# A change to a kernel

A Trainium2 kernel in raw Bass. Each change is traced through the code before it is run; then its result is given, and at the end why.

## The inputs

From the reference program:

~~~python
D_MODEL = 1024
BATCH = 1
SEQ = 512
DEPTH = 1
GRID_W = 64
ATT_HEADS = 8
ATT_KV_HEADS = 2
ATT_HEAD_DIM = 64
ATT_WIDTH = ATT_HEADS * ATT_HEAD_DIM
ATT_KV_WIDTH = ATT_KV_HEADS * ATT_HEAD_DIM
Q_BLOCK = 128
ROPE_THETA = 10000.0
HG_HEADS = 4
HG_DK = 128
HG_DV = 128
HG_WIDTH_K = HG_HEADS * HG_DK
HG_WIDTH_V = HG_HEADS * HG_DV
HG_CHUNK = 64
N_BRANCH = 2
IN_SPLITS = (ATT_WIDTH, ATT_KV_WIDTH, ATT_KV_WIDTH,
             HG_WIDTH_K, HG_WIDTH_K, HG_WIDTH_K, HG_WIDTH_V, HG_WIDTH_V,
             N_BRANCH * D_MODEL)
IN_WIDTH = sum(IN_SPLITS)
PEER_HEADS = 8
PEER_NKEYS = 128
PEER_N_EXPERTS = PEER_NKEYS * PEER_NKEYS
PEER_DKEY = 256
PEER_TOPK = 16
PEER_TOKEN_BLOCK = 128
PLE_DIM = 256
EPS = 1e-6
DEPTH_2 = 2
MIX_A = D_MODEL // 2
RET_HEADS = 4
RET_HEAD_DIM = (D_MODEL - MIX_A) // RET_HEADS
RET_WIDTH = RET_HEADS * RET_HEAD_DIM
IN_COLS = 2 * MIX_A + 4 * RET_WIDTH
CONV_WIDTH = 31
RET_CHUNK = 128
ROPE_BASE = 10000.0
S5_GROUP = 16
S5_STATE = 64
def setup_inputs(seed=0):
    out = dict(first_inputs(seed))
    for name, value in second_inputs(seed + 1).items():
        if name != "x":
            out[name + "_2"] = value
    return out
def setup_inputs(seed=0):
    import zlib
    import numpy as np
    out = dict(_drawn_inputs(seed))
    spreads = {}
    factors = {'norm_mix': 3.305,
     'q_norm': 8.0,
     'k_norm': 8.0,
     'hg_lb_raw': 6.599,
     'hg_out_norm': 11.364,
     'norm_ffn': 20.522,
     'norm_ple': 200.0,
     'conv_b_2': 8.0,
     'cln_g_2': 48.471,
     'cln_b_2': 200.0,
     's5_lam_re_2': 200.0,
     'norm_g_2': 4.999,
     'ada_b_2': 3.746,
     's5_lam_im_2': 64.0,
     's5_log_step_2': 64.0,
     's5_b_re_2': 64.0,
     's5_b_im_2': 64.0,
     's5_c_re_2': 64.0,
     's5_c_im_2': 64.0,
     's5_d_2': 3.492,
     'w_glu_a_2': 3.038,
     'w_glu_b_2': 8.0}
    for name, (base, spread) in spreads.items():
        noise = np.random.default_rng([zlib.crc32(name.encode()), seed]).standard_normal(out[name].shape)
        drawn = base * np.exp(spread * noise) if base else spread * noise
        out[name] = jnp.asarray(drawn.astype(out[name].dtype))
    for name, factor in factors.items():
        out[name] = (out[name] * factor).astype(out[name].dtype)
    return out
~~~

## The kernel

This version passes the check below. Parts that the changes do not touch are left out, as marked.

~~~python
from contextlib import ExitStack
import numpy as np
import concourse.bass as bass
from concourse import mybir
F32 = mybir.dt.float32
U32 = mybir.dt.uint32
ALU = mybir.AluOpType
ACT = mybir.ActivationFunctionType
AX = mybir.AxisListType
P = 128
S = 512
D = 1024
KT = D // P
TT = S // P
EPS = 1e-6
AH, AKV, AD = 8, 2, 64
GH, GD = 4, 128
GC, GB = 64, 16
NCH, NBL = S // GC, GC // GB
PH, PK, PN, PX = 8, 16, 128, 128 * 128
RH = 4
MA = D // 2
CW = 31
FF = 4 * D
SG, SC, SP = 64, 16, 64
ST = 8
SN = S // ST
SB = 4
# ... lines 29 to 45 left out
CONST_AT = {}
# ... lines 47 to 62 left out
    rot = np.zeros((P, P))
# ... lines 64 to 71 left out
    t["cos_ret"], t["sin_ret"] = (np.tile(f(ang), (2, 1)) for f in (np.cos, np.sin))
    rot = np.zeros((P, P))
# ... lines 74 to 103 left out
    return np.ascontiguousarray(out, dtype=np.float32)
# ... lines 105 to 107 left out
class Steps:
    def __init__(self, eng, sem):
        self.eng, self.sem, self.base, self.n = eng, sem, 0, 0
    def mark(self, ins):
        self.n += 1
        ins.then_inc(self.sem, 1)
    def wait(self, lag=0):
        self.eng.wait_ge(self.sem, self.base + (self.n - lag))
    def __call__(self, ins):
        self.mark(ins)
        self.wait()
    def enter(self, i, per):
        self.start, self.per = self.base + self.n, per
        self.base, self.n = i * per + self.start, 0
    def leave(self, count):
        assert self.n == self.per, (self.n, self.per)
        self.base, self.n = self.start + count * self.per, 0
# ... lines 125 to 127 left out
    def const(self, name):
        at, n = CONST_AT[name]
        return self.dram["consts"][:, at:at + n]
    def col(self, name, at=0, n=None):
        a, k = COL_AT[name]
        return self.cols[:, a + at:a + at + (k - at if n is None else n)]
# ... lines 134 to 137 left out
        self.sems, self.core = [], core
# ... lines 139 to 148 left out
    def sb(self, name, shape, dt=F32):
        return self.ctx.enter_context(self.nc.sbuf_tensor(name + self.tag, shape, dt))
    def ps(self, name, shape):
        return self.ctx.enter_context(self.nc.psum_tensor(name + self.tag, shape, F32))
    def sem(self, name):
        self.sems.append(self.nc.alloc_semaphore(name + self.tag))
        return self.sems[-1]
    def block(self):
        return self.ctx.enter_context(self.nc.Block())
def load_stage(core):
    with Stage(core) as st:
        landed = st.sem("landed")
        block = st.block()
# ... lines 162 to 173 left out
        self.core, self.part, R = core, part, self.RING
        self.c = st.sb("c_row", [P, D])
        self.ring = st.sb("ada_ring", [P, R, self.PER, D])
        self.c_landed, self.silu, self.multiplied, self.added = (st.sem(n) for n in ("c_landed", "silu", "ada_multiplied", "added"))
        self.landed = [st.sem(f"ada_landed{s}") for s in range(R)]
        self.loads = 12 * KT // self.PARTS // self.PER
    def gpsimd(self, pool):
        at = self.part * self.loads * P
# ... lines 182 to 195 left out
        mod = self.core.mod
# ... lines 197 to 210 left out
        scale = mod[:, :].rearrange("p (n c k) -> p n c k", c=3, k=KT)[:, :, 1, :]
# ... lines 212 to 216 left out
def linear(core, w, kt, width, chunks, src, evac, token_major=False, engine="scalar", after=None, beside=None):
# ... lines 218 to 220 left out
        ring = st.sb("ring", [P, 2, kt * width])
        acc = st.ps("acc", [P, 2, 4, 512])
        landed = [st.sem("landed0"), st.sem("landed1")]
        some = min(2, kt)
        part_landed = [st.sem(f"part_landed{i}") for i in range(kt // some)]
        multiplied, slot_free = st.sem("multiplied"), st.sem("slot_free")
        side = beside(core, st) if beside else None
        block = st.block()
# ... lines 229 to 276 left out
            def _(dve):
                with dve.Fori(0, chunks // 2) as i:
                    for s in range(2):
                        dve.wait_ge(slot_free, i * 2 + 1 + s)
                        after(dve, i * 2 + s)
# ... lines 282 to 286 left out
            def _(act):
                if side:
                    side.scalar(act)
                take_out(act)
        else:
            @block.vector
            def _(dve):
                take_out(dve)
def tiles_to(dst, per, func=None, scale=1.0):
    def evac(act, c, j, bank):
        out = dst[:, bass.ds(c * per + j, 1), :].rearrange("p a s -> p (a s)")
        return act.activation(out, bank, func or ACT.Copy, scale=scale)
    return evac
def tokens_to(dst, width):
    def evac(act, c, j, bank):
        return act.activation(dst[:, j, bass.ds(c * width, width)], bank, ACT.Copy)
    return evac
def add_to_x(core, per, gate=None, gate_at=0):
    def evac(dve, c, j, bank):
        x = core.xT[:, bass.ds(c * per + j, 1), :].rearrange("p a s -> p (a s)")
        if gate is None:
            return dve.tensor_tensor(x, bank, x, ALU.add)
        return dve.scalar_tensor_tensor(x, bank, gate[:, bass.ds(c * per + j + gate_at, 1)], x,
                                        ALU.mult, ALU.add)
    return evac
def norm(core, gain, bias=None, out=None):
# ... lines 313 to 315 left out
        sq = st.sb("sq", [P, KT, S])
        rstd = st.sb("rstd", [P, S])
        ms = st.ps("ms", [P, S])
        squared, squared2, summed, v_step, rooted, scaled, scaled2 = (st.sem(n) for n in (
            "squared", "squared2", "summed", "v_step", "rooted", "scaled", "scaled2"))
        block = st.block()
# ... lines 322 to 338 left out
        def _(pe):
            for n in range(KT):
                k = n // 2 + HALF * (n % 2)
                pe.wait_ge(squared2 if n % 2 else squared, n // 2 + 1)
                last = pe.matmul(ms[:, :], core.mats["ones"][:, :], sq[:, k, :], start=(n == 0), stop=(n == KT - 1))
            last.then_inc(summed, 1)
# ... lines 345 to 357 left out
        def _(pool):
            pool.wait_ge(v_step, 2)
            for k in range(MINE, KT):
                pool.tensor_tensor(out[:, k, :], core.xT[:, k, :], rstd[:, :], ALU.mult).then_inc(scaled2, 1)
# ... lines 362 to 364 left out
        cs = st.sb("cs", [P, 2, S])
        kr = st.sb("kr", [P, S])
        qr = st.sb("qr", [P, S])
        sq, xn, a1, a2, rstd = (st.sb(n, [P, S]) for n in ("sq", "xn", "a1", "a2", "rstd"))
# ... lines 369 to 371 left out
        sc = st.ps("sc", [P, 4, S])
        pt = st.ps("pt", [P, 2, S])
        po = st.ps("po", [P, 2, S])
        pn, pr = po[:, 0, :], po[:, 1, :]
        landed, squared, summed, v_step, rooted, normed, turned, rotated = (
            st.sem(n) for n in ("landed", "squared", "summed", "v_step", "rooted", "normed", "turned", "rotated"))
        st_unit = st.sem("unit_step")
        scored, maxed, expd, scaled, transposed, copied, mixed, out_done = (
            st.sem(n) for n in ("scored", "maxed", "expd", "scaled", "transposed", "copied", "mixed", "out_done"))
        block = st.block()
        @block.sync
        def _(sp):
            sp.dma_start(cs[:, 0, :], core.const("cos_att")).then_inc(landed, 16)
            sp.dma_start(cs[:, 1, :], core.const("sin_att")).then_inc(landed, 16)
# ... lines 386 to 422 left out
                def mix(a):
                    pe.wait_ge(copied, j * 8 + (4 * a + 4))
                    for b in range(TT):
                        last = pe.matmul(po[64 * a:64 * a + 64, a, :], v[:, b, 64 * a:64 * a + 64],
                                         probT[:, b, a, :], start=(b == 0), stop=(b == TT - 1))
                    last.then_inc(mixed, 1)
# ... lines 429 to 496 left out
        v_step, maxed, expd, sig, kept, gated = (st.sem(x) for x in ("v_step", "maxed", "expd", "sig", "kept", "gated"))
        block = st.block()
# ... lines 499 to 539 left out
        at = st.sb("at", [P, 2, TT, GC])
        state = st.sb("state", [P, 2, P])
        sq, rstd, on = (st.sb(n, [P, S]) for n in ("sq", "rstd", "on"))
# ... lines 543 to 545 left out
        po = st.ps("po", [P, 2, 512])
# ... lines 547 to 551 left out
        block = st.block()
        ident = core.mats["ident"]
        @block.sync
        def _(sp):
            sp.dma_start(reset[:, :, :], core.const("reset").rearrange("p (d s) -> p d s", d=2)).then_inc(landed, 16)
            sp.dma_start(causal[:, :, :, :], core.const("causal").rearrange("p (d t c) -> p d t c", d=2, t=TT)).then_inc(landed, 16)
# ... lines 558 to 691 left out
        v_step = st.sem("v_step")
        block = st.block()
        @block.vector
        def _(dve):
            step = Steps(dve, v_step)
            step(dve.tensor_tensor(y_att[:, :, :], y_att[:, :, :], gates[:, 0:KT, :], ALU.mult))
            step(dve.tensor_tensor(y_hg[:, :, :], y_hg[:, :, :], gates[:, KT:2 * KT, :], ALU.mult))
            dve.tensor_tensor(m[:, :, :], y_att[:, :, :], y_hg[:, :, :], ALU.add)
# ... lines 700 to 735 left out
def peer_scores(core, qT, h_tm, scores):
    with Stage(core) as st:
# ... lines 738 to 740 left out
        landed, transposed, copied, scored, taken = (st.sem(n) for n in ("landed", "transposed", "copied", "scored", "taken"))
        block = st.block()
        @block.sync
        def _(sp):
            sp.dma_start(keys[:, :, :], core.dram["sub_keys"].rearrange("p (h n) -> p h n", n=PN)).then_inc(landed, 16)
# ... lines 746 to 770 left out
        def _(act):
            for n in range(2 * TT):
                act.wait_ge(transposed, n + 1)
                act.activation(h_tm[:, n // 2, (n % 2) * 512:(n % 2 + 1) * 512], pt[:, n % 4, :], ACT.Copy).then_inc(copied, 1)
        @block.vector
        def _(dve):
            for n in range(4 * TT):
                dve.wait_ge(scored, n + 1)
                dve.tensor_copy(scores[:, 2 * n:2 * n + 2, :, :],
                                pq[:, n % 4, :].rearrange("p (h q n) -> p h q n", q=2, n=PN)).then_inc(taken, 1)
            dve.memset(scores[:, UNITS:UNITS + 1, :, :], 0.0)
def peer_experts(core, h_tm, scores, y_tm):
    G = PK // 2
    with Stage(core) as st:
        iota = st.sb("iota", [P, PK])
        sc, rest = st.sb("sc", [P, 2, PN]), st.sb("rest", [P, 2, PN])
# ... lines 787 to 791 left out
        part = st.sb("part", [P, 2, PK], U32)
# ... lines 793 to 802 left out
        po = st.ps("po", [P, D])
# ... lines 804 to 809 left out
        block = st.block()
        @block.sync
        def _(sp):
            sp.dma_start(iota[:, :], core.const("iota16")).then_inc(landed, 16)
# ... lines 814 to 899 left out
        def _(act):
# ... lines 901 to 904 left out
            with act.Fori(0, TT) as t:
                with act.Fori(0, PH // 2) as hh:
                    for par in range(2):
                        unit = t * PH + hh * 2 + par
                        for g in range(2):
# ... lines 910 to 912 left out
                            for s in range(G):
                                act.wait_ge(v_free, unit * PK + (G * g + s + 1))
                                act.activation(diag[:, g, s, :], core.mats["ident"][:, :], ACT.Copy,
                                               scale=wt[:, g, s:s + 1]).then_inc(diag_ready, 1)
# ... lines 917 to 943 left out
        block = st.block()
        @block.tensor
        def _(pe):
            for k in range(KT):
                for t in range(TT):
                    last = pe.transpose(pt[:, k, t * P:(t + 1) * P], y_tm[:, t, k * P:(k + 1) * P], core.mats["ident"][:, :])
                last.then_inc(transposed, 1)
        @block.vector
        def _(dve):
            for k in range(KT):
                dve.wait_ge(transposed, k + 1)
                dve.tensor_tensor(core.xT[:, k, :], pt[:, k, :], core.xT[:, k, :], ALU.add)
# ... lines 956 to 968 left out
def ple(core):
    norm(core, core.col("norm_ple"))
    with Stage(core) as st:
        pT = st.sb("pT", [P, 2, S])
        gate = st.sb("gate", [P, KT, S])
        proj = st.sb("proj", [P, KT, S])
        with Stage(core) as st2:
            landed = st2.sem("landed")
            block = st2.block()
            @block.sync
            def _(sp):
                sp.dma_start(pT[:, :, :], core.dram["pT"].rearrange("p (k s) -> p k s", k=2)).then_inc(landed, 16)
                sp.wait_ge(landed, 16)
        linear(core, core.dram["w_ple_gate"], KT, 512, 2, core.hT, tiles_to(gate, 4, ACT.Sigmoid))
        linear(core, core.dram["w_ple_proj"], 2, 512, 2, pT, tiles_to(proj, 4))
        with Stage(core) as st2:
            v_step = st2.sem("v_step")
            block = st2.block()
            @block.vector
            def _(dve):
                step = Steps(dve, v_step)
                step(dve.tensor_tensor(gate[:, :, :], gate[:, :, :], proj[:, :, :], ALU.mult))
                dve.tensor_tensor(core.xT[:, :, :], core.xT[:, :, :], gate[:, :, :], ALU.add)
def modulated_norm(core, which):
    norm(core, core.gain[:, which * KT:(which + 1) * KT], bias=core.mod[:, 3 * KT * which:3 * KT * which + KT])
def gate_col(which):
    return 3 * KT * which + 2 * KT
def feed_forward(core, layer, beside=None):
# ... lines 997 to 1004 left out
def deep_linear(core, w, src, gate, gate_at, beside=None):
    slices = FF // D
    with Stage(core) as st:
        ring = st.sb("ring", [P, 2, KT * 512])
        acc = st.ps("acc", [P, 4, S])
        landed = [st.sem("landed0"), st.sem("landed1")]
        part_landed = [st.sem(f"part_landed{i}") for i in range(KT // 2)]
        multiplied, added = st.sem("multiplied"), st.sem("added")
        load, scalar, vector = beside(core, st) if beside else (None, None, None)
        block = st.block()
# ... lines 1015 to 1018 left out
        def _(sp):
            for i, sem in enumerate(part_landed):
                part = slice(i * 1024, (i + 1) * 1024)
                sp.dma_start(ring[:, 0, part], w[0:P, part]).then_inc(sem, 16)
            sp.dma_start(ring[:, 1, :], w[P:2 * P, :]).then_inc(landed[1], 16)
            with sp.Fori(1, slices) as i:
                for s in range(2):
                    sp.wait_ge(multiplied, i * 2 - 1 + s)
                    sp.dma_start(ring[:, s, :], w[bass.ds((i * 2 + s) * P, P), :]).then_inc(landed[s], 16)
        @block.tensor
        def _(pe):
# ... lines 1030 to 1037 left out
            for i, sem in enumerate(part_landed):
# ... lines 1039 to 1043 left out
            for half in range(2):
                if half:
                    pe.wait_ge(landed[0], 32)
                    pe.wait_ge(added, 1)
                    multiply(0)
                for n in range(1, slices):
                    pe.wait_ge(landed[n % 2], half * 32 + (n // 2 + n % 2) * 16)
                    multiply(n)
        @block.vector
        def _(dve):
            if beside:
                vector(dve)
            take = add_to_x(core, 4, gate, gate_at)
            with dve.Fori(0, 2) as half:
                dve.wait_ge(multiplied, half * 4 + 4)
# ... lines 1059 to 1210 stand in the diff
        v = st.sb("v", [P, TT, RH * P])
# ... lines 1212 to 1225 stand in the diff
PI_SAFE = 3.1415925
TURN_HI = 6.28125
TURN_MID = float(np.float32(TWO_PI - TURN_HI))
TURN_LO = TWO_PI - TURN_HI - TURN_MID
def reduced(dve, step, x, turns, exact=True):
    step(dve.tensor_scalar(turns, x, 1.0 / TWO_PI, ROUND, ALU.mult, ALU.add))
    step(dve.tensor_scalar(turns, turns, ROUND, None, ALU.subtract))
    for part in (TURN_HI, TURN_MID, TURN_LO) if exact else (TURN_HI, TURN_MID):
        step(dve.scalar_tensor_tensor(x, turns, -part, x, ALU.mult, ALU.add))
def angles(dve, step, sin_of, cos_of):
# ... lines 1236 to 1238 left out
    step(dve.tensor_scalar(cos_of, cos_of, -1.0, np.pi / 2, ALU.mult, ALU.add))
def s5_powers(core, st, p):
    N = 2 * SG
# ... lines 1242 to 1246 left out
    cs = st.sb("cs", [P, 2, N])
# ... lines 1248 to 1250 left out
    landed, v_step, ready, done = (st.sem(n) for n in ("k_landed", "powers_step", "powers_ready", "powers_done"))
    li = core.col("s5_li")
    def load(pool):
        pool.dma_start(sign[:, :], core.const("sign")).then_inc(landed, 16)
        for i, name in enumerate(("power_b", "power_c")):
            pool.dma_start(k[:, i, :, :], core.const(name).rearrange("p (n t) -> p n t", t=ST)).then_inc(landed, 16)
    def scalar(act):
        act.activation(dt[:, :], core.col("s5_step"), ACT.Exp).then_inc(done, 1)
# ... lines 1259 to 1261 left out
        act.activation(cs[:, :, :], cs[:, :, :], ACT.Sin).then_inc(done, 1)
# ... lines 1263 to 1269 left out
        step = Steps(dve, v_step)
# ... lines 1271 to 1324 left out
def s5_to_chunks(core, h2, u):
    with Stage(core) as st:
        p1 = st.ps("p1", [P, 4, 512])
        p2 = st.ps("p2", [P, 4, 512])
        turned, copied, turned2, copied2 = (st.sem(n) for n in ("turned", "copied", "turned2", "copied2"))
        block = st.block()
        ident = core.mats["ident"]
        @block.tensor
        def _(pe):
            for n in range(2 * ST):
                t, half = divmod(n, 2)
                if n >= 4:
                    pe.wait_ge(copied, n - 3)
                for k in range(4):
                    last = pe.transpose(p1[0:SN, n % 4, k * P:(k + 1) * P], core.hT[:, half * 4 + k, t::ST], ident[:, :])
                last.then_inc(turned, 1)
            pe.wait_ge(copied, 2 * ST)
# ... lines 1342 to 1348 left out
        def _(act):
            for n in range(2 * ST):
                t, half = divmod(n, 2)
                act.wait_ge(turned, n + 1)
                act.activation(h2[0:SN, half * 32:(half + 1) * 32, t * SC:(t + 1) * SC],
                               p1[0:SN, n % 4, :].rearrange("p (g c) -> p g c", c=SC), ACT.Copy).then_inc(copied, 1)
            for n in range(SG // 8):
                act.wait_ge(turned2, n + 1)
                act.activation(u[:, n * 8:(n + 1) * 8, :], p2[:, n % 4, :].rearrange("p (g c) -> p g c", c=SN),
                               ACT.Copy).then_inc(copied2, 1)
def s5_scan(core, h2, u, pb, pc, r8, th8):
    GDN = 2 * SB
    ROUNDS = SG // SB
    TAPS = 2 * ST - 1
    N = SB * SN
    with Stage(core) as st:
# ... lines 1365 to 1374 left out
        th, turns, cosT, sinT, decay = (st.sb(n, [P, GDN, SN]) for n in ("th", "turns", "cosT", "sinT", "decay"))
        tp = st.sb("tp", [P, GDN, TAPS, SC])
        x1 = st.sb("x1", [P, 2, SB * (SB + 1) * SC])
        taps = st.sb("taps", [SB * SC, TAPS * SC])
# ... lines 1379 to 1394 left out
        landed = [st.sem(f"landed{par}") for par in range(2)]
        block = st.block()
# ... lines 1397 to 1508 left out
        def _(act):
            def prepare(n, par, first=False):
# ... lines 1511 to 1514 left out
                act.activation(x1[:, :, :].rearrange("p d (g c) -> p d g c", c=(SB + 1) * SC)[:, :, :, 0:SC],
                               bc[:, par, 2, :, :].rearrange("p (d g) c -> p d g c", d=2), ACT.Copy,
                               scale=sign[:, 1:2]).then_inc(x1_made, 1)
# ... lines 1518 to 1532 left out
                act.activation(cosT[:, :, :], turns[:, :, :], ACT.Sin, scale=-1.0, bias=quarter[:, 0:1]).then_inc(sined, 1)
            act.wait_ge(fixed, 80)
            act.wait_ge(v_step, 4)
            prepare_all(act, prepare)
        @block.tensor
        def _(pe):
            ident = core.mats["ident"]
            def turn(n):
                pe.wait_ge(powers, n * 2 + 2)
                for half in range(2):
                    t0 = 0 if half == 0 else ST - 1
                    for q in range(SB):
                        last = pe.transpose(pA[:, half, q * P:(q + 1) * P], tp[:, half * SB + q, t0:t0 + ST, :], ident[:, :])
                    last.then_inc(w1_turned, 1)
# ... lines 1547 to 1597 left out
def s5_from_chunks(core, z, zT):
    with Stage(core) as st:
        zt = st.sb("zt", [SN, ST, D])
        pt = st.ps("pt", [P, 4, 512])
        turned, copied, activated = (st.sem(n) for n in ("turned", "copied", "activated"))
        block = st.block()
        @block.scalar
        def _(act):
            for t in range(ST):
                act.activation(zt[0:SN, t, :].rearrange("p (g c) -> p g c", c=SC), z[0:SN, :, t * SC:(t + 1) * SC],
                               ACT.Gelu_apprx_tanh).then_inc(activated, 1)
        @block.tensor
        def _(pe):
            pe.wait_ge(activated, ST)
            for k in range(KT):
                if k >= 4:
                    pe.wait_ge(copied, k - 3)
# ... lines 1615 to 1617 left out
                last.then_inc(turned, 1)
        @block.vector
        def _(dve):
            for k in range(KT):
                dve.wait_ge(turned, k + 1)
                dve.tensor_copy(zT[:, k, :].rearrange("p (c t) -> p t c", t=ST),
                                pt[:, k % 4, :].rearrange("p (t c) -> p t c", c=SN)).then_inc(copied, 1)
def second_mixer1(core, p):
# ... lines 1626 to 1633 left out
    with Stage(core) as st:
        gate = st.sb("gate", [P, KT, S])
# ... lines 1636 to 1638 left out
        with Stage(core) as st2:
            v_step = st2.sem("v_step")
            block = st2.block()
            @block.vector
            def _(dve):
                step = Steps(dve, v_step)
                step(dve.tensor_tensor(gate[:, :, :], gate[:, :, :], lin[:, :, :], ALU.mult))
                at = gate_col(2)
                for k in range(KT):
                    dve.scalar_tensor_tensor(core.xT[:, k, :], gate[:, k, :], core.mod[:, at + k:at + k + 1],
                                             core.xT[:, k, :], ALU.mult, ALU.add)
def feed_forward_and_s5(core):
    with Stage(core) as st:
        p = Powers(st)
        feed_forward(core, 0, lambda core, st: s5_powers(core, st, p))
        second_mixer1(core, p)
def final_norm(core):
    norm(core, core.col("norm_f"), out=core.xT)
def lay_out_more(f, d):
    d["w_peer"] = by_chunks(f["peer_wq"][0], 512)
    d["sub_keys"] = f["peer_subkeys"][0].reshape(2 * PH, PN, P).transpose(2, 0, 1).reshape(P, -1)
    d["peer_u"], d["peer_v"] = f["peer_u"][0], f["peer_v"][0]
    d["pT"] = by_chunks(f["p"][0, 0].T, S)
    d["w_ple_gate"] = by_chunks(f["ple_gate"][0], 512)
    d["w_ple_proj"] = by_chunks(f["ple_proj"][0], 512)
# ... lines 1664 to 1674 stand in the diff
        w = f["w_fc2_2"][i].reshape(FF // D, D, 2, 512)
        d[f"w_fc2_{i}"] = np.concatenate([by_chunks(w[k, :, n], 512) for n in range(2) for k in range(FF // D)])
    d["w_glu_a"], d["w_glu_b"] = (by_chunks(f[n][0], 512) for n in ("w_glu_a_2", "w_glu_b_2"))
    d["s5_d"] = f["s5_d_2"]
    b = [f[n][0].transpose(2, 0, 1, 3) for n in ("s5_b_re_2", "s5_b_im_2")]
    c = [f[n][0].transpose(3, 0, 1, 2) for n in ("s5_c_re_2", "s5_c_im_2")]
    four = np.stack([np.concatenate(p, 0) for p in (b, b[::-1], c, c[::-1])], 1)
    d["s5_bc"] = (four.reshape(P, 4, 2, SG // SB, SB, SC).transpose(3, 0, 1, 2, 4, 5).reshape(SG // SB * P, -1))
def build(nc, dram, out):
    core = Core(nc, dram)
    with ExitStack() as ctx:
        def sb(name, shape):
            return ctx.enter_context(nc.sbuf_tensor(name, shape, F32))
        core.xT = sb("xT", [P, KT, S])
        core.hT = sb("hT", [P, KT, S])
        core.cols = sb("cols", [P, N_COLS])
        core.mats = {n: sb(n, [P, P]) for n in ("ident", "ones", "ones64", "rot_att")}
        core.mod, core.gain = sb("mod", [P, 12 * KT]), sb("gain", [P, 4 * KT])
# ... lines 1693 to 1695 left out
        with Stage(core) as st:
# ... lines 1697 to 1699 left out
            def _(sp):
                sp.dma_start(out.rearrange("p (k s) -> p k s", k=KT), core.xT[:, :, :]).then_inc(written, 16)
                sp.wait_ge(written, 16)
def by_chunks(w, width):
    k, n = w.shape
    return np.ascontiguousarray(
        w.reshape(k // P, P, n // width, width).transpose(2, 1, 0, 3).reshape(-1, k // P * width))
def columns(v):
    return v.reshape(-1, P).T
def lay_out(a):
# ... lines 1710 to 1713 left out
    part = [w_in[:, o[i]:o[i + 1]] for i in range(9)]
    pair = np.arange(AH).reshape(2, 4).T.reshape(-1)
# ... lines 1716 to 1753 left out
~~~

## The check

Each version is built for the chip and then run in the instruction-level simulator with its race detector on. The run must end, and the outputs must be finite and agree with the reference within bounds. A version can fail by a data race, a semaphore race, a deadlock, NaN or inf, wrong values, a read of memory that it has not written, or a refusal by the build. The simulator fills memory that was never written with NaN and refuses most reads of bytes that still belong to an earlier tile.

## Change 1, to the kernel above

~~~diff
--- before.py
+++ after.py
@@ -1059,152 +1059,13 @@
                 for j in range(4):
                     last = take(dve, half, j, acc[:, j, :])
                 last.then_inc(added, 1)
-def conv_and_retention(core, apad, gate, qk, v, conv, o):
-    pad = CW // 2
-    with Stage(core) as st:
-        cs = st.sb("cs", [P, 2, S])
-        rot = st.sb("rot", [P, P])
-        turned_ = st.sb("turned_", [P, 8, S])
-        decay = st.sb("decay", [P, RH, TT, S])
-        w = st.sb("w", [P, 4, S])
-        pr = st.ps("pr", [P, 2, S])
-        sc = st.ps("sc", [P, 2, S])
-        po = st.ps("po", [P, 2, S])
-        landed, v_step, turned, copied, p_step, scored, taken, weighted, mixed, out_done = (st.sem(n) for n in (
-            "landed", "v_step", "turned", "copied", "p_step", "scored", "taken", "weighted", "mixed", "out_done"))
-        block = st.block()
-        @block.sync
-        def _(sp):
-            for dst, name in ((rot[:, :], "rot_ret"), (cs[:, 0, :], "cos_ret"), (cs[:, 1, :], "sin_ret")):
-                sp.dma_start(dst, core.const(name)).then_inc(landed, 16)
-            sp.dma_start(decay[:, :, :, :], core.const("decay").rearrange("p (h t s) -> p h t s", h=RH, t=TT)).then_inc(landed, 16)
-        @block.vector
-        def _(dve):
-            step = Steps(dve, v_step)
-            a = apad[:, :, pad:pad + S]
-            step.mark(dve.memset(apad[:, :, 0:pad], 0.0))
-            step.mark(dve.memset(apad[:, :, pad + S:], 0.0))
-            step(dve.tensor_tensor(a, a, gate[:, :, :], ALU.mult))
-            taps = core.col("conv_w").rearrange("p (j w) -> p j w", w=CW)
-            for j in range(4):
-                step.mark(dve.tensor_scalar(conv[:, j, :], apad[:, j, 0:S], taps[:, j, 0:1],
-                                            core.col("conv_b", j, 1), ALU.mult, ALU.add))
-            with dve.Fori(1, CW) as tap:
-                step.enter(tap - 1, 4)
-                for j in range(4):
-                    step.wait(lag=3)
-                    step.mark(dve.scalar_tensor_tensor(
-                        conv[:, j, :], apad[:, j, bass.ds(tap, S)], taps[:, j, bass.ds(tap, 1)], conv[:, j, :],
-                        ALU.mult, ALU.add))
-                step.leave(CW - 1)
-        @block.tensor
-        def _(pe):
-            pe.wait_ge(landed, 64)
-            for i in range(8):
-                if i >= 2:
-                    pe.wait_ge(copied, i - 1)
-                pe.matmul(pr[:, i % 2, :], rot[:, :], qk[:, i, :], start=True, stop=True).then_inc(turned, 1)
-            pe.wait_ge(p_step, 3)
-            for u in range(RH * TT + 2):
-                if u < RH * TT:
-                    h, m = divmod(u, TT)
-                    if u >= 2:
-                        pe.wait_ge(taken, u - 1)
-                    pe.matmul(sc[:, u % 2, :], qk[:, 4 + h, m * P:(m + 1) * P], qk[:, h, :],
-                              start=True, stop=True).then_inc(scored, 1)
-                if u >= 2:
-                    h, m = divmod(u - 2, TT)
-                    pe.wait_ge(weighted, u - 1)
-                    if m == 0 and h >= 2:
-                        pe.wait_ge(out_done, h - 1)
-                    pe.matmul(po[:, h % 2, :], v[:, m, h * P:(h + 1) * P], w[:, m, :], start=(m == 0),
-                              stop=(m == TT - 1)).then_inc(mixed, 1)
-        @block.scalar
-        def _(act):
-            for i in range(8):
-                act.wait_ge(turned, i + 1)
-                act.activation(turned_[:, i, :], pr[:, i % 2, :], ACT.Copy).then_inc(copied, 1)
-            for u in range(RH * TT + 4):
-                if u < RH * TT:
-                    act.wait_ge(scored, u + 1)
-                    if u >= 4:
-                        act.wait_ge(mixed, u - 3)
-                    act.activation(w[:, u % 4, :], sc[:, u % 2, :], ACT.Copy, scale=P ** -0.5).then_inc(taken, 1)
-                if u >= 7 and u % TT == 3:
-                    h = u // TT - 1
-                    act.wait_ge(mixed, TT * (h + 1))
-                    act.activation(o[:, h, :], po[:, h % 2, :], ACT.Copy).then_inc(out_done, 1)
-        @block.gpsimd
-        def _(pool):
-            step = Steps(pool, p_step)
-            pool.wait_ge(landed, 64)
-            pool.wait_ge(copied, 8)
-            step.mark(pool.tensor_tensor(qk[:, :, :], qk[:, :, :], cs[:, 0, :].unsqueeze(1).to_broadcast([P, 8, S]), ALU.mult))
-            step(pool.tensor_tensor(turned_[:, :, :], turned_[:, :, :], cs[:, 1, :].unsqueeze(1).to_broadcast([P, 8, S]), ALU.mult))
-            step(pool.tensor_tensor(qk[:, :, :], qk[:, :, :], turned_[:, :, :], ALU.add))
-            for u in range(RH * TT):
-                h, m = divmod(u, TT)
-                pool.wait_ge(taken, u + 1)
-                pool.tensor_tensor(w[:, m, :], w[:, m, :], decay[:, h, m, :], ALU.mult).then_inc(weighted, 1)
-def conv_and_retention_norms(core, conv, o, gate, cat):
-    with Stage(core) as st:
-        sq = st.sb("sq", [P, 8, S])
-        mu = st.sb("mu", [P, S])
-        rstd = st.sb("rstd", [P, S])
-        rh = st.sb("rh", [P, RH, S])
-        pm = st.ps("pm", [P, 2, S])
-        ph = st.ps("ph", [P, RH, S])
-        v_step, squared, summed, rooted = (st.sem(n) for n in ("v_step", "squared", "summed", "rooted"))
-        block = st.block()
-        ones = core.mats["ones"]
-        @block.tensor
-        def _(pe):
-            for j in range(4):
-                last = pe.matmul(pm[:, 0, :], ones[:, :], conv[:, j, :], start=(j == 0), stop=(j == 3))
-            last.then_inc(summed, 1)
-            pe.wait_ge(squared, 1)
-            for h in range(RH):
-                last = pe.matmul(ph[:, h, :], ones[:, :], sq[:, 4 + h, :], start=True, stop=True)
-            last.then_inc(summed, 1)
-            pe.wait_ge(squared, 2)
-            for j in range(4):
-                last = pe.matmul(pm[:, 1, :], ones[:, :], sq[:, j, :], start=(j == 0), stop=(j == 3))
-            last.then_inc(summed, 1)
-        @block.scalar
-        def _(act):
-            act.activation(sq[:, 4:8, :], o[:, :, :], ACT.Square).then_inc(squared, 1)
-            act.wait_ge(v_step, 2)
-            act.activation(sq[:, 0:4, :], conv[:, :, :], ACT.Square).then_inc(squared, 1)
-            act.wait_ge(v_step, 3)
-            act.activation(rh[:, :, :], rh[:, :, :], ACT.Sqrt).then_inc(rooted, 1)
-            act.wait_ge(v_step, 4)
-            act.activation(rstd[:, :], rstd[:, :], ACT.Sqrt).then_inc(rooted, 1)
-            act.wait_ge(v_step, 5 + 1 + 2 + 4)
-            for j in range(4):
-                act.activation(cat[:, j, :], conv[:, j, :], ACT.Silu, bias=core.col("cln_b", j, 1))
-        @block.vector
-        def _(dve):
-            step = Steps(dve, v_step)
-            dve.wait_ge(summed, 1)
-            step(dve.tensor_scalar(mu[:, :], pm[:, 0, :], 1.0 / MA, None, ALU.mult))
-            step(dve.tensor_tensor(conv[:, :, :], conv[:, :, :], mu[:, :].unsqueeze(1).to_broadcast([P, 4, S]), ALU.subtract))
-            dve.wait_ge(summed, 2)
-            step(dve.tensor_scalar(rh[:, :, :], ph[:, :, :], 1.0 / P, EPS, ALU.mult, ALU.add))
-            dve.wait_ge(summed, 3)
-            step(dve.tensor_scalar(rstd[:, :], pm[:, 1, :], 1.0 / MA, EPS, ALU.mult, ALU.add))
-            dve.wait_ge(rooted, 1)
-            step(dve.reciprocal(rh[:, :, :], rh[:, :, :]))
-            step(dve.tensor_tensor(o[:, :, :], o[:, :, :], rh[:, :, :], ALU.mult))
-            step(dve.tensor_tensor(cat[:, 4:8, :], o[:, :, :], gate[:, :, :], ALU.mult))
-            dve.wait_ge(rooted, 2)
-            step(dve.reciprocal(rstd[:, :], rstd[:, :]))
-            for j in range(4):
-                step.mark(dve.scalar_tensor_tensor(conv[:, j, :], conv[:, j, :], core.col("cln_g", j, 1), rstd[:, :],
-                                                   ALU.mult, ALU.mult))
+CONV_STEPS = 2 + 2 * (2 + 2 * CW)
 def second_mixer0(core):
     modulated_norm(core, 0)
+    pad = CW // 2
     d = core.dram
     with Stage(core) as st:
+        ring = st.sb("ring", [P, 2, KT * 512])
         apad = st.sb("apad", [P, 4, S + CW - 1])
         agate = st.sb("agate", [P, 4, S])
         qk = st.sb("qk", [P, 8, S])
@@ -1212,14 +1073,283 @@
         g = st.sb("g", [P, 4, S])
         conv = st.sb("conv", [P, 4, S])
         o = st.sb("o", [P, RH, S])
-        linear(core, d["w2_val"], KT, 256, 2, core.hT, tiles_to(apad[:, :, CW // 2:CW // 2 + S], 2))
-        linear(core, d["w2_gate"], KT, 256, 2, core.hT, tiles_to(agate, 2, ACT.Sigmoid))
-        linear(core, d["w2_qk"], KT, 512, 2, core.hT, tiles_to(qk, 4))
-        linear(core, d["w2_v"], KT, 256, 2, core.hT, tokens_to(v, 256), token_major=True)
-        linear(core, d["w2_g"], KT, 256, 2, core.hT, tiles_to(g, 2, ACT.Silu))
-        conv_and_retention(core, apad, agate, qk, v, conv, o)
-        conv_and_retention_norms(core, conv, o, g, core.hT)
-    linear(core, d["w2_out"], KT, 512, 2, core.hT, add_to_x(core, 4, core.mod, gate_col(0)), engine="vector")
+        cs = st.sb("cs", [P, 2, S])
+        rot = st.sb("rot", [P, P])
+        decay = st.sb("decay", [P, RH, TT, S])
+        w = st.sb("w", [P, 4, S])
+        r1, r2 = st.sb("r1", [P, 2, S]), st.sb("r2", [P, 2, S])
+        sq = st.sb("sq", [P, 4, S])
+        mu, rstd, rh = (st.sb(n, [P, S]) for n in ("mu", "rstd", "rh"))
+        acc = st.ps("acc", [P, 3, S])
+        pr = st.ps("pr", [P, 2, S])
+        po = st.ps("po", [P, 2, S])
+        pstat = st.ps("pstat", [P, S])
+        part_landed = [st.sem(f"part_landed{i}") for i in range(4)]
+        w_landed = [st.sem(f"w_landed{s}") for s in range(2)]
+        (tables, made, taken, added, v_step, turned, turn_free, roped, weighted, mixed, summed, stat_free, centred,
+         squared, rooted, a_done, r_done) = (st.sem(n) for n in (
+             "tables", "made", "taken", "added", "v_step", "turned", "turn_free", "roped", "weighted", "mixed", "summed",
+             "stat_free", "centred", "squared", "rooted", "a_done", "r_done"))
+        block = st.block()
+        ones = core.mats["ones"]
+        chunks = [d["w2_va"][i * P:(i + 1) * P, :] for i in range(2)]
+        chunks += [d["w2_qk"][i * P:(i + 1) * P, :] for i in range(2)]
+        chunks += [d["w2_v"][:, :], d["w2_g"][:, :]]
+        chunks += [d["w2_out"][i * P:(i + 1) * P, :] for i in range(2)]
+        @block.sync
+        def _(sp):
+            for i, sem in enumerate(part_landed):
+                part = slice(i * 1024, (i + 1) * 1024)
+                sp.dma_start(ring[:, 0, part], chunks[0][:, part]).then_inc(sem, 16)
+            sp.dma_start(ring[:, 1, :], chunks[1]).then_inc(w_landed[1], 16)
+            for dst, name in ((rot[:, :], "rot_ret"), (cs[:, 0, :], "cos_ret"), (cs[:, 1, :], "sin_ret")):
+                sp.dma_start(dst, core.const(name)).then_inc(tables, 16)
+            for c in range(2, 8):
+                sp.wait_ge(made, 4 * (c - 1))
+                sp.dma_start(ring[:, c % 2, :], chunks[c]).then_inc(w_landed[c % 2], 16)
+                if c == 3:
+                    sp.dma_start(decay[:, :, :, :], core.const("decay").rearrange("p (h t s) -> p h t s", h=RH, t=TT)).then_inc(tables, 16)
+        @block.tensor
+        def _(pe):
+            def at(c, k, j):
+                return ring[:, c % 2, k * 512 + j * P:k * 512 + (j + 1) * P]
+            def bank_free(n):
+                if n >= 27:
+                    pe.wait_ge(added, n - 26)
+                elif n >= 3:
+                    pe.wait_ge(taken, n - 2)
+            def job(n):
+                c, j = divmod(n, 4)
+                if j == 0:
+                    pe.wait_ge(w_landed[c % 2], 16 * (c // 2 + c % 2))
+                bank_free(n)
+                for k in range(KT):
+                    if c == 4:
+                        last = pe.matmul(acc[:, n % 3, :], core.hT[:, k, j * P:(j + 1) * P],
+                                         ring[:, 0, k * 512:(k + 1) * 512], start=(k == 0), stop=(k == KT - 1))
+                    else:
+                        last = pe.matmul(acc[:, n % 3, :], at(c, k, j), core.hT[:, k, :], start=(k == 0), stop=(k == KT - 1))
+                last.then_inc(made, 1)
+            def turn(i):
+                if i >= 2:
+                    pe.wait_ge(turn_free, i - 1)
+                pe.wait_ge(taken, 9 + i)
+                pe.matmul(pr[:, i % 2, :], rot[:, :], qk[:, i, :], start=True, stop=True).then_inc(turned, 1)
+            def score(u):
+                h, m = divmod(u, TT)
+                if u < 2:
+                    pe.wait_ge(turn_free, 7 + u)
+                else:
+                    pe.wait_ge(weighted, u - 1)
+                if m == 0:
+                    pe.wait_ge(roped, 2 * h + 2)
+                pe.matmul(pr[:, u % 2, :], qk[:, 2 * h + 1, m * P:(m + 1) * P], qk[:, 2 * h, :],
+                          start=True, stop=True).then_inc(turned, 1)
+            def mix(u):
+                h, m = divmod(u, TT)
+                pe.wait_ge(weighted, u + 1)
+                if m == 0 and h >= 2:
+                    pe.wait_ge(r_done, h - 1)
+                pe.matmul(po[:, h % 2, :], v[:, m, h * P:(h + 1) * P], w[:, u % 4, :], start=(m == 0),
+                          stop=(m == TT - 1)).then_inc(mixed, 1)
+            def mean():
+                pe.wait_ge(v_step, CONV_STEPS)
+                for j in range(4):
+                    last = pe.matmul(pstat[:, :], ones[:, :], conv[:, j, :], start=(j == 0), stop=(j == 3))
+                last.then_inc(summed, 1)
+            def variance():
+                pe.wait_ge(squared, 4)
+                for j in range(4):
+                    last = pe.matmul(pstat[:, :], ones[:, :], sq[:, j, :], start=(j == 0), stop=(j == 3))
+                last.then_inc(summed, 1)
+            def head(h):
+                pe.wait_ge(squared, 5 + h)
+                pe.wait_ge(stat_free, 2 + h)
+                pe.matmul(pstat[:, :], ones[:, :], sq[:, h, :], start=True, stop=True).then_inc(summed, 1)
+            def out(n, k):
+                src = conv[:, k, :] if k < 4 else o[:, k - 4, :]
+                return pe.matmul(acc[:, n % 3, :], at(n // 4, k, n % 4), src, start=(k == 0), stop=(k == KT - 1))
+            for part, sem in enumerate(part_landed):
+                pe.wait_ge(sem, 16)
+                for j in range(3):
+                    for k in (2 * part, 2 * part + 1):
+                        last = pe.matmul(acc[:, j, :], at(0, k, j), core.hT[:, k, :], start=(k == 0), stop=(k == KT - 1))
+                    if part == 3:
+                        last.then_inc(made, 1)
+            bank_free(3)
+            for k in range(KT):
+                last = pe.matmul(acc[:, 0, :], at(0, k, 3), core.hT[:, k, :], start=(k == 0), stop=(k == KT - 1))
+            last.then_inc(made, 1)
+            for n in range(4, 17):
+                job(n)
+            mean()
+            pe.wait_ge(tables, 64)
+            turn(0)
+            turn(1)
+            job(17)
+            turn(2)
+            turn(3)
+            job(18)
+            variance()
+            turn(4)
+            turn(5)
+            job(19)
+            turn(6)
+            turn(7)
+            job(20)
+            score(0)
+            score(1)
+            job(21)
+            pe.wait_ge(taken, 20)
+            mix(0)
+            score(2)
+            mix(1)
+            score(3)
+            job(22)
+            mix(2)
+            score(4)
+            mix(3)
+            score(5)
+            job(23)
+            for u in range(4, RH * TT):
+                mix(u)
+                if u + 2 < RH * TT:
+                    score(u + 2)
+                if u % TT == 1:
+                    head(u // TT - 1)
+            pe.wait_ge(w_landed[0], 64)
+            pe.wait_ge(a_done, 4)
+            for n in range(24, 27):
+                bank_free(n)
+                for k in range(4):
+                    out(n, k)
+                if n == 25:
+                    head(3)
+            for k in range(4, KT):
+                pe.wait_ge(r_done, k - 3)
+                for n in range(24, 27):
+                    last = out(n, k)
+                    if k == KT - 1:
+                        last.then_inc(made, 1)
+            for n in range(27, 32):
+                if n == 28:
+                    pe.wait_ge(w_landed[1], 64)
+                bank_free(n)
+                for k in range(KT):
+                    last = out(n, k)
+                last.then_inc(made, 1)
+        @block.scalar
+        def _(act):
+            def take(n, dst, func=ACT.Copy):
+                act.wait_ge(made, n + 1)
+                act.activation(dst, acc[:, n % 3, :], func).then_inc(taken, 1)
+            for j in range(4):
+                take(2 * j, apad[:, j, pad:pad + S])
+                take(2 * j + 1, agate[:, j, :], ACT.Sigmoid)
+            for i in range(8):
+                take(8 + i, qk[:, i, :])
+            take(16, v[:, 0, :])
+            act.wait_ge(centred, 1)
+            for j in range(4):
+                act.activation(sq[:, j, :], conv[:, j, :], ACT.Square).then_inc(squared, 1)
+            take(17, v[:, 1, :])
+            take(18, v[:, 2, :])
+            act.wait_ge(stat_free, 2)
+            act.activation(rstd[:, :], rstd[:, :], ACT.Sqrt).then_inc(rooted, 1)
+            take(19, v[:, 3, :])
+            take(20, g[:, 0, :], ACT.Silu)
+            for j in range(4):
+                act.wait_ge(centred, 2 + j)
+                act.activation(conv[:, j, :], conv[:, j, :], ACT.Silu, bias=core.col("cln_b", j, 1)).then_inc(a_done, 1)
+            for j in range(1, 4):
+                take(20 + j, g[:, j, :], ACT.Silu)
+            for h in range(RH):
+                act.wait_ge(mixed, TT * (h + 1))
+                act.activation(sq[:, h, :], po[:, h % 2, :], ACT.Square).then_inc(squared, 1)
+                act.wait_ge(stat_free, 3 + h)
+                act.activation(rh[:, :], rh[:, :], ACT.Sqrt).then_inc(rooted, 1)
+        @block.vector
+        def _(dve):
+            step = Steps(dve, v_step)
+            taps = core.col("conv_w").rearrange("p (j w) -> p j w", w=CW)
+            def convolve(pair):
+                for j in pair:
+                    dve.wait_ge(taken, 2 * j + 2)
+                    a = apad[:, j, pad:pad + S]
+                    step.mark(dve.tensor_tensor(a, a, agate[:, j, :], ALU.mult))
+                step.wait()
+                for j in pair:
+                    step.mark(dve.tensor_scalar(conv[:, j, :], apad[:, j, 0:S], taps[:, j, 0:1],
+                                                core.col("conv_b", j, 1), ALU.mult, ALU.add))
+                for tap in range(1, CW):
+                    for j in pair:
+                        step.wait(lag=1)
+                        step.mark(dve.scalar_tensor_tensor(conv[:, j, :], apad[:, j, tap:tap + S], taps[:, j, tap:tap + 1],
+                                                           conv[:, j, :], ALU.mult, ALU.add))
+            def rope(i):
+                dve.wait_ge(turned, i + 1)
+                if i >= 2:
+                    dve.wait_ge(roped, i - 1)
+                step.mark(dve.tensor_tensor(r1[:, i % 2, :], qk[:, i, :], cs[:, 0, :], ALU.mult))
+                dve.tensor_tensor(r2[:, i % 2, :], pr[:, i % 2, :], cs[:, 1, :], ALU.mult).then_inc(turn_free, 1)
+                step.wait()
+                dve.wait_ge(turn_free, i + 1)
+                dve.tensor_tensor(qk[:, i, :], r1[:, i % 2, :], r2[:, i % 2, :], ALU.add).then_inc(roped, 1)
+            def weigh(u):
+                h, m = divmod(u, TT)
+                dve.wait_ge(turned, 9 + u)
+                if u >= 4:
+                    dve.wait_ge(mixed, u - 3)
+                dve.scalar_tensor_tensor(w[:, u % 4, :], pr[:, u % 2, :], P ** -0.5, decay[:, h, m, :],
+                                         ALU.mult, ALU.mult).then_inc(weighted, 1)
+            def head_sum(h):
+                dve.wait_ge(summed, 3 + h)
+                dve.tensor_scalar(rh[:, :], pstat[:, :], 1.0 / P, EPS, ALU.mult, ALU.add).then_inc(stat_free, 1)
+            def head_out(h):
+                dve.wait_ge(rooted, 2 + h)
+                step(dve.reciprocal(rh[:, :], rh[:, :]))
+                step(dve.tensor_tensor(rh[:, :], rh[:, :], g[:, h, :], ALU.mult))
+                dve.tensor_tensor(o[:, h, :], po[:, h % 2, :], rh[:, :], ALU.mult).then_inc(r_done, 1)
+            step.mark(dve.memset(apad[:, :, 0:pad], 0.0))
+            step(dve.memset(apad[:, :, pad + S:], 0.0))
+            convolve((0, 1))
+            convolve((2, 3))
+            assert step.n == CONV_STEPS, step.n
+            dve.wait_ge(summed, 1)
+            dve.tensor_scalar(mu[:, :], pstat[:, :], 1.0 / MA, None, ALU.mult).then_inc(stat_free, 1)
+            dve.wait_ge(stat_free, 1)
+            dve.tensor_tensor(conv[:, :, :], conv[:, :, :], mu[:, :].unsqueeze(1).to_broadcast([P, 4, S]),
+                              ALU.subtract).then_inc(centred, 1)
+            dve.wait_ge(tables, 64)
+            for i in range(4):
+                rope(i)
+            dve.wait_ge(summed, 2)
+            dve.tensor_scalar(rstd[:, :], pstat[:, :], 1.0 / MA, EPS, ALU.mult, ALU.add).then_inc(stat_free, 1)
+            rope(4)
+            rope(5)
+            dve.wait_ge(rooted, 1)
+            step(dve.reciprocal(rstd[:, :], rstd[:, :]))
+            rope(6)
+            rope(7)
+            for j in range(4):
+                dve.scalar_tensor_tensor(conv[:, j, :], conv[:, j, :], core.col("cln_g", j, 1), rstd[:, :],
+                                         ALU.mult, ALU.mult).then_inc(centred, 1)
+            dve.wait_ge(taken, 24)
+            for u in range(RH * TT):
+                weigh(u)
+                if u >= 7 and u % TT == 3:
+                    head_sum(u // TT - 1)
+                if u >= 8 and u % TT == 0:
+                    head_out(u // TT - 2)
+            head_out(2)
+            head_sum(3)
+            head_out(3)
+            for n in range(24, 32):
+                dve.wait_ge(made, n + 1)
+                x = core.xT[:, n - 24, :]
+                at = gate_col(0) + n - 24
+                dve.scalar_tensor_tensor(x, acc[:, n % 3, :], core.mod[:, at:at + 1], x,
+                                         ALU.mult, ALU.add).then_inc(added, 1)
 def feed_forward1(core):
     feed_forward(core, 1)
 TWO_PI = 2.0 * np.pi
@@ -1664,11 +1794,14 @@
     d["ada_w"] = f["ada_w_2"].transpose(0, 2, 1).reshape(-1, 2, P, D).transpose(0, 2, 1, 3).reshape(-1, 2 * D)
     d["c_row"] = f["c_2"].reshape(1, D)
     w = f["w_in_2"][0]
-    for i, name in enumerate(("w2_val", "w2_gate")):
-        d[name] = by_chunks(w[:, i * MA:(i + 1) * MA], 256)
-    d["w2_qk"] = by_chunks(w[:, 2 * MA:4 * MA], 512)
-    d["w2_v"] = by_chunks(w[:, 4 * MA:5 * MA], 256)
-    d["w2_g"] = by_chunks(w[:, 5 * MA:], 256)
+    val, gate = w[:, 0:MA], w[:, MA:2 * MA]
+    pairs = [x[:, j * P:(j + 1) * P] for j in range(4) for x in (val, gate)]
+    d["w2_va"] = by_chunks(np.concatenate(pairs, 1), 512)
+    q, k = w[:, 2 * MA:3 * MA], w[:, 3 * MA:4 * MA]
+    pairs = [x[:, h * P:(h + 1) * P] for h in range(RH) for x in (q, k)]
+    d["w2_qk"] = by_chunks(np.concatenate(pairs, 1), 512)
+    d["w2_v"] = by_chunks(w[:, 4 * MA:5 * MA], 512)
+    d["w2_g"] = by_chunks(w[:, 5 * MA:], 512)
     d["w2_out"] = by_chunks(f["w_out_2"][0], 512)
     for i in range(2):
         d[f"w_fc1_{i}"] = by_chunks(f["w_fc1_2"][i], 512)
~~~

### Trace

1. The diff, hunk by hunk.
 - Hunk 1 removes `conv_and_retention` and `conv_and_retention_norms` with their semaphores, and adds `CONV_STEPS`.
 - Hunks 1 and 2 rewrite `second_mixer0` as one stage. Its buffers are `ring` (2 slots), `apad`, `agate`, `qk`, `v`, `g`, `conv`, `o`, `cs`, `rot`, `decay`, `w`, `r1`, `r2`, `sq`, `mu`, `rstd` and `rh`. PSUM holds `acc` (3), `pr` (2), `po` (2) and `pstat` (1). There are 4 + 2 + 17 semaphores, and new queues for sync, tensor, scalar and vector; gpsimd drops out.
 - Hunk 3 repacks weights: `w2_va` alternates val and gate column tiles, `w2_qk` alternates q and k, and `w2_v` and `w2_g` become 512 wide.

2. Space. PSUM is 3+2+2+1 = 8 banks, exactly the eight that the Trainium skill's PSUM page gives. SBUF bytes per partition for the stage: ring 32768, apad 8672, agate 8192, qk 16384, v, g, conv and o 32768, cs 4096, rot 512, decay 32768, w 8192, r1 and r2 8192, sq 8192, mu, rstd and rh 6144, which is 166880. The visible core buffers (xT, hT, mats, mod, gain) add 35328, giving 202208. Against about 208 KiB, about 10,600 bytes remain for `cols` and anything in left-out lines. `N_COLS` is left out, so the total cannot be closed, but nothing printed exceeds the limit.

3. Layout. With `pairs` in the order val0, gate0, val1, gate1, job 2j gives val j and job 2j+1 gives gate j. That matches `take(2 * j, apad...)` and `take(2 * j + 1, agate...)`. The q/k pairs put q of head h at tile 2h and k at 2h+1, and `score` uses `qk[:, 2 * h + 1, ...]` against `qk[:, 2 * h, :]`. Each chunk is P rows by 8*512 = 4096, the width of one ring slot.

4. Loading. Chunk 0 lands in quarters on `part_landed`, chunk 1 on `w_landed[1]`. Then `for c in range(2, 8)` waits `made >= 4(c-1)`. For c=2 this is made 4, so jobs 0 to 3 have finished with slot 0; for c=7 it is made 24, after job 23. Reuse is safe. `job` waits: c=1 for `w_landed[1]` 16, c=2 for `w_landed[0]` 16, c=3 for 32, c=4 for 32, c=5 for 48. Slot 0 increments come only from c=2, 4 and 6, at most 48; slot 1's come from c=1, 3, 5 and 7, at most 64. Each DMA is issued only after its predecessor on the same slot was waited for, so increments do not mix. `tables` is waited for only at its total: three tables plus decay, 64.

5. First jobs. Jobs 0, 1 and 2 fill banks 0, 1 and 2, with `made` incremented in the last part. `bank_free(3)` waits taken 1, which frees bank 0. Job 16 waits taken 14, which frees the bank of job 13. ScalarE takes 0 to 16 without any other wait, so this phase advances.

6. Convolution. Does `CONV_STEPS` match? The memsets give 2; each pair gives 2 gating steps, 2 first taps and 30*2 further taps, 64. The total is 2+128 = 130, and the constant is 2+2*(2+62) = 130. For an accumulator row j the previous writer is two marks back, and `step.wait(lag=1)` covers it. The apad margins written by memset do not overlap the centre written by ScalarE. The gating waits for taken 2j+2, so val and gate are both in.

7. Mean and centring. `mean` waits `v_step` 130, and VectorE waits summed 1 before it reads `pstat`, then stat_free 1 before it reads `mu`. ScalarE squares after centred 1. `variance` waits squared 4, which follows stat_free 1 through centred, so overwriting `pstat` is ordered.

8. Rope. `turn(i)` waits taken 9+i and turn_free i-1; `rope(i)` waits turned i+1, then roped i-1 for the two-slot `r1`/`r2`, then its own product steps. Is `qk[:, i, :]` overwritten while TensorE still reads it? turned i+1 is raised by the matmul that reads it, so no. Turns 0 to 7 need nothing that VectorE does later: variance, needed by `wait_ge(summed, 2)` after rope(3), follows turn(3) and job(18) on TensorE. Job 18 waits taken 16, already reached.

9. Next ScalarE stretch. After the squares it takes 17 and 18, waits stat_free 2, increments rooted 1, takes 19 and 20, and waits centred 2 to 5 for Silu. VectorE does rope(4), rope(5), rooted 1, rope(6), rope(7), then raises centred to 5. Its in-place scaling of `conv` follows the squares' reads through summed 2. ScalarE then reaches `take(21)`, `take(22)`, `take(23)`.

10. TensorE at this point: job(19), turn(6), turn(7), job(20), score(0), score(1), job(21). score(0) waits turn_free 7 and roped 2; score(1) waits turn_free 8. Job 21 waits taken 19, met by take(18). Then come `pe.wait_ge(taken, 20)`, met, and `mix(0)`.

11. What does `mix(0)` need? `pe.wait_ge(weighted, u + 1)`, so weighted 1. The only increment of `weighted` is in `weigh`. On VectorE, `weigh(0)` stands after `dve.wait_ge(taken, 24)`. taken 24 requires take(23), which waits made 24. TensorE has issued jobs 0 to 21 only, so made stands at 22; job(22) and job(23) come after `mix(0)` on its queue. ScalarE can do take(21), reaching taken 22, and then stops at made 23.

12. Can anything else break this circle? TensorE waits for weighted 1, VectorE for taken 24, ScalarE for made 23. `made` is raised only by TensorE and `taken` only by ScalarE. SP waits for made 24 before chunk 7 and changes neither. Each queue meets its wait in program order; the pull-ahead that the Trainium skill's TensorE page describes concerns weight loads, and matmuls stay in program order. The cycle is therefore real on every schedule.

13. Remaining places. Before the output projection stands `pe.wait_ge(w_landed[0], 64)`. By step 4 that semaphore ends at 48, since chunk 0 used `part_landed`. This wait too can never be met. Its partner, `pe.wait_ge(w_landed[1], 64)`, matches four loads.

14. Later PSUM use, briefly. `weigh` reads one PSUM operand, and `score(u)` for u >= 2 waits weighted u-1 before it reuses its `pr` bank. `head(h)` waits stat_free 2+h, and `head_out` reads `po` before r_done, which `mix` awaits for h >= 2. No disorder shows there, though the run never gets so far.

15. Weighing. No unordered access was found in the part that runs before the stop. Two permanent waits were found. The first met is the circle at `mix(0)` and `dve.wait_ge(taken, 24)`; the second, unsatisfiable by count alone, is `w_landed[0]` at 64 against 48. Both are certain on every schedule. The forecast is a deadlock in `second_mixer0`; the only reservation is the unseen size of `cols`.

Verdict before the run: it deadlocks (chance of passing: 2 in 100).

### Result

The version deadlocked.

~~~text
DeadlockException: Deadlock detected!
simulate(): machine quiescent with 51 timeline(s) still parked — deadlock:
  core 0 I-4800: parked on SemWait { wait: SyncWait { sync_type: semaphore, id: 129, ant_name: Some("made_34"), wait_mode: sem_ge_imm, wait_value: Some(24), wait_reg: None }, receive_overhead_ns: 0 }
  core 0 I-5047: parked on SemWait { wait: SyncWait { sync_type: semaphore, id: 136, ant_name: Some("weighted_34"), wait_mode: sem_ge_imm, wait_value: Some(1), wait_reg: None }, receive_overhead_ns: 29 }
  core 0 I-5282: parked on SemWait { wait: SyncWait { sync_type: semaphore, id: 129, ant_name: Some("made_34"), wait_mode: sem_ge_imm, wait_value: Some(23), wait_reg: None }, receive_overhead_ns: 8 }
[cut]
~~~

## Trying a fix

Steps 11 and 12 found the circle: the message parks `mix(0)` at weighted 1, `take(22)` at made 23 and chunk 7's load at made 24; VectorE's line is cut. Only `head_out` needs `g`, so the `taken` wait belongs there. Step 13's count must become 48.

~~~diff
--- before.py
+++ after.py
@@ -1218,5 +1218,5 @@
                 if u % TT == 1:
                     head(u // TT - 1)
-            pe.wait_ge(w_landed[0], 64)
+            pe.wait_ge(w_landed[0], 48)
             pe.wait_ge(a_done, 4)
             for n in range(24, 27):
@@ -1307,4 +1307,5 @@
                 dve.tensor_scalar(rh[:, :], pstat[:, :], 1.0 / P, EPS, ALU.mult, ALU.add).then_inc(stat_free, 1)
             def head_out(h):
+                dve.wait_ge(taken, 21 + h)
                 dve.wait_ge(rooted, 2 + h)
                 step(dve.reciprocal(rh[:, :], rh[:, :]))
@@ -1335,5 +1336,4 @@
                 dve.scalar_tensor_tensor(conv[:, j, :], conv[:, j, :], core.col("cln_g", j, 1), rstd[:, :],
                                          ALU.mult, ALU.mult).then_inc(centred, 1)
-            dve.wait_ge(taken, 24)
             for u in range(RH * TT):
                 weigh(u)
~~~

`weigh(0)` now needs only turned 9 and the tables, so `mix(0)` and jobs 22 and 23 follow. `head_out(0)` comes after `weigh(8)`, past job 23, and waits taken 21 for `g[:, 0, :]`. Chunks 2, 4 and 6 give `w_landed[0]` exactly 48. The remaining risk lies in code not yet run: `head_sum(3)` rewrites `rh` after `head_out(2)` read it, with only VectorE's queue order between them. Chance of passing: 87 in 100.

The patched version failed with a data race.

~~~text
RaceCondition: Single-core race (core 0)
WRITE(rh_34) without proper synchronization with prior op READ(rh_34) which is DVE instruction #2391, but this WRITE is only synchronized with DVE instructions through #2390.
Prior Instruction I-5698 : DVE TensorTensor wait:S[v_step_34]>=145 out=[dt.float32@o_34_set+1024:[[2048, 128], [1, 512]]] in=[dt.float32@po_34_set:[[1024, 128], [1, 512]], dt.float32@rh_34_set:[[512, 128], [1, 512]]] op=AluOpType.mult  update:S[r_done_34]++1
Current Instruction I-5700 : DVE TensorScalarPtr wait:S[summed_34]>=6 out=[dt.float32@rh_34_set:[[512, 128], [1, 512]]] in=[dt.float32@pstat_34_set:[[512, 128], [1, 512]], 0.0078125, 0.000001] op0=AluOpType.mult reverse0=False op1=AluOpType.add reverse1=False apply_transpose=False is_tensor_scalar_addr=False is_scalar_tensor_tensor=False is_tensor_tensor_scan=False negate_second_output=False  update:S[stat_free_34]++1
~~~

### A second try, on top of the first

The run shows both permanent waits gone; the race is one that they hid. I-5698 is the last product of `head_out(2)`: its v_step 145 is 130 + 8 for `rope` + 1 for `rstd` + 6, and it reads `rh` and raises `r_done` to 3. I-5700, with summed 6, is `head_sum(3)`, which rewrites `rh`. That summed 6 comes from `head(3)`, and TensorE has waited only for r_done 2, in `mix(12)`, so VectorE is synchronized through #2390, not #2391. The change's single `rh` with this call order brought it about. For heads 1 and 2, `mix(8)` and `mix(12)` waited for r_done 1 and 2 before `head(1)` and `head(2)`. A repair can make the rewrite wait for the previous head's product. Placed in `head_sum`, it covers every head.

~~~diff
--- before.py
+++ after.py
@@ -1304,4 +1304,6 @@
                                          ALU.mult, ALU.mult).then_inc(weighted, 1)
             def head_sum(h):
+                if h:
+                    dve.wait_ge(r_done, h)
                 dve.wait_ge(summed, 3 + h)
                 dve.tensor_scalar(rh[:, :], pstat[:, :], 1.0 / P, EPS, ALU.mult, ALU.add).then_inc(stat_free, 1)
~~~

`head_sum(3)` now waits for r_done 3, raised by the `head_out(2)` product that reads `rh`. `head_sum(1)` and `head_sum(2)` wait for 1 and 2, raised by earlier calls on the same queue, so no circle arises. No buffer or semaphore is added. What remains unrun is `head_out(3)` and the output projection; there `made`, `added`, `a_done` and both weight counts add up, so a further hidden fault looks unlikely. Chance of passing: 92 in 100.

The patched version passed the check.

The last run confirms that the wait for `r_done` in `head_sum` removes the race and that the block ends with right values; it was not run on a chip. No run tested the moved `taken` wait or the count 48 alone. The patch cures the faults and keeps the change's one interleaved stage. For heads 1 and 2 the added wait repeats an order that `mix` already gave. Two sentences of the second try need mending. The #2390 of the message does not come from TensorE's wait for r_done 2: it comes from VectorE's own wait for v_step 145, which covers the product with `g`, while r_done 2 covers only the product of `head_out(1)`. The output projection was not wholly unrun either: the race came after summed 6, so TensorE had already passed `w_landed[0]` at 48 and `a_done` at 4, and had issued the first four matmuls of jobs 24 and 25.

## Why change 1 failed

The deciding rule comes from the code: each queue meets its waits in program order, so a wait must not depend on work that another queue holds behind a wait for an increment that this queue makes only later. Before the change, `linear` for `w2_g` was a stage of its own and finished before any weighting. A chip would hang too, since no increment can arrive; this follows from the code and was not run on a chip.

The race has a second rule, from its message: the checker does not take VectorE's queue order as ordering a write after an earlier read, so a wait or an explicit drain must. The old norms gave each head its own part of `rh`, and `step` waited after each product.

The trace in hindsight. The forecast was right. Steps 10 to 12 decided it. Step 13's second fault, 64 against 48, is real by count and was masked in this run; the patched version, with 48, passed. Step 14 is false: "No disorder shows there". The checker reported a race there once the waits were mended: the waits in `mix` order `rh` for h = 1 and 2, but none does for h = 3. Step 2 left the SBUF total open because `N_COLS` is left out; the version was built and simulated, which settles it.

To carry over. When several stages are interleaved by hand into one block, follow each bulk wait such as `taken` 24 back to the jobs that raise it, and check that none stands on a queue behind a wait that needs, directly or through another queue, an increment that this engine makes only after the bulk wait. Also recount each final wait on a semaphore when the first load was moved to other semaphores. Where one buffer now serves every head, trace the wait behind each reuse, the last one included.
